# A change to a kernel

A Trainium2 kernel in raw Bass. Each change is traced through the code before it is run; then its result is given, and at the end why.

## The inputs

From the reference program:

~~~python
D_MODEL = 1024
BATCH = 1
SEQ = 256
DEPTH = 2
HEAD_DIM = 64
A_HEADS = 8
A_KV_HEADS = 2
B_GROUPS = ((128, 1), (512, 4), (2048, 16))
B_HEADS_PER_GROUP = 4
B_HEADS = len(B_GROUPS) * B_HEADS_PER_GROUP
GRID_W = 64
ROPE_THETA = 10000.0
Q_BLOCK = 128
N_EXPERTS = 16
N_GROUPS = 4
EXPERTS_PER_GROUP = N_EXPERTS // N_GROUPS
TOP_K = 2
D_EXPERT = 256
LN_EPS = 1e-5
RMS_EPS = 1e-6
DN_ALPHA = (2.0 * DEPTH) ** 0.25
DN_BETA = (8.0 * DEPTH) ** -0.25
A_Q = A_HEADS * HEAD_DIM
A_KV = A_KV_HEADS * HEAD_DIM
B_W = B_HEADS * HEAD_DIM
B_OUT = B_HEADS_PER_GROUP * HEAD_DIM
N_IN = A_Q + 2 * A_KV + 3 * B_W + 2 * D_MODEL
IN_SPLITS = (A_Q, A_Q + A_KV, A_Q + 2 * A_KV, A_Q + 2 * A_KV + B_W,
             A_Q + 2 * A_KV + 2 * B_W, A_Q + 2 * A_KV + 3 * B_W)
CHUNK = 64
N_A_LAYERS = max(1, DEPTH // 2)
N_B_LAYERS = DEPTH - N_A_LAYERS
GLA_HEADS = 4
GLA_DK = D_MODEL // 2 // GLA_HEADS
GLA_DV = D_MODEL // GLA_HEADS
GLA_GATE_RANK = 16
GLA_GATE_TAU = 16.0
DIFF_HEADS = 8
def setup_inputs(seed=0):
    out = dict(first_inputs(seed))
    for name, value in second_inputs(seed + 1).items():
        if name != "x":
            out[name + "_2"] = value
    return out
def setup_inputs(seed=0):
    import zlib
    import numpy as np
    out = dict(_drawn_inputs(seed))
    spreads = {}
    factors = {'b_ada': 3.032,
     'q_norm_g': 8.0,
     'k_norm_g': 8.0,
     'a_b_gate_2': 4.058,
     'a_g_norm_2': 7.878,
     'b_lam_k1_2': 2.88,
     'b_lam_q2_2': 64.0,
     'b_lam_k2_2': 200.0,
     'b_g_sub_2': 22.014,
     'moe_b_group_2': 7.162,
     'moe_b_router_2': 8.0}
    for name, (base, spread) in spreads.items():
        noise = np.random.default_rng([zlib.crc32(name.encode()), seed]).standard_normal(out[name].shape)
        drawn = base * np.exp(spread * noise) if base else spread * noise
        out[name] = jnp.asarray(drawn.astype(out[name].dtype))
    for name, factor in factors.items():
        out[name] = (out[name] * factor).astype(out[name].dtype)
    return out
~~~

## The kernel

This version passes the check below. Parts that the changes do not touch are left out, as marked.

~~~python
import math
from contextlib import ExitStack
import numpy as np
import concourse.bass as bass
from concourse import mybir
F32 = mybir.dt.float32
F32R = mybir.dt.float32r
BF16 = mybir.dt.bfloat16
I32 = mybir.dt.int32
ALU = mybir.AluOpType
ACT = mybir.ActivationFunctionType
AX = mybir.AxisListType.X
P = 128
T = 256
TT = T // P
D = 1024
KD = D // P
DEPTH = 2
# ... lines 19 to 23 left out
NE = 16
F_1, F_2 = 256, 512
CHUNK = 64
GH, GDK, GDV = 4, 128, 256
LR = 16
DH = 8
DDV = 128
BUCKETS, MAX_DIST = 32, 128
ALPHA = (2.0 * DEPTH) ** 0.25
# ... lines 33 to 38 left out
W = 512
# ... lines 40 to 44 left out
CAP = P // 2
# ... lines 46 to 117 left out
    def made(self, sem):
        self.own[sem.name] = self.own.get(sem.name, 0) + 1
        return self.own[sem.name]
    def seen(self, sem, n=1):
        self.others[sem.name] = self.others.get(sem.name, 0) + n
        return self.others[sem.name]
# ... lines 124 to 129 left out
def nth(j):
    return j // 4 + 1
# ... lines 132 to 163 left out
def build(nc, x, consts, vecs, cols, rows, ln_vecs, stream, rel_rows, out):
    with ExitStack() as ctx:
        def sb(name, n, parts=P):
            return ctx.enter_context(nc.sbuf_tensor(name, [parts, n], F32))
        def sb_twin(name, n, parts=P):
            at = -(-nc.sbuf_base // 32) * 32
            return sb(name, n, parts), nc.alloc_sbuf_tensor_at(f"{name}_r", [parts, n], F32R, offset=at)
        def sem(name):
            return ctx.enter_context(nc.semaphore(name))
        ring = [sb(f"ring{i}", SLOT) for i in range(RING)]
        x_sb, ln_sb = (sb(n, 2 * D) for n in ("x_sb", "ln_sb"))
        (xn_sb, xn_r), (ht_sb, ht_r), (mt_sb, mt_r) = (sb_twin(n, 2 * D) for n in ("xn_sb", "ht_sb", "mt_sb"))
        cst, vec, col = sb("cst", N_CONST + 2 * D), sb("vec", N_VECS - N_EARLY_VECS), sb("col", N_COLS - N_EARLY_COLS)
        gain_sb = cst[:, N_CONST:N_CONST + 2 * D]
        early = sb("early", SLOT)
        row, ada_acc = early[0:32, 0:N_ROWS], early[:, N_ROWS:N_ROWS + 2 * W]
        col_early = early[:, N_ROWS + 2 * W:N_ROWS + 2 * W + N_EARLY_COLS]
        vec_early = early[:, N_ROWS + 2 * W + N_EARLY_COLS:N_ROWS + 2 * W + N_EARLY_COLS + N_EARLY_VECS]
        silu_wide = cst[:, CONST["spare"][0]:CONST["spare"][0] + KD * 32]
# ... lines 183 to 189 stand in the diff
        comb_slot = sb("comb_slot", PAIRS)
        before_h, ones_h, chosen_h = (ctx.enter_context(nc.sbuf_tensor(n, [P, w], BF16))
                                      for n, w in (("before_h", P), ("ones_h", P), ("chosen_h", TT * NE)))
        CHOSEN = chosen_h[:, :].rearrange("p (t n) -> p t n", t=TT)
        overflow = ctx.enter_context(nc.sbuf_tensor("overflow", [P, 1], I32))
        neg_max, exp_sum, share = sb("neg_max", 8), sb("exp_sum", 8), sb("share", 8)
        lam = sb("lam", 8)
        route_w = sb("route_w", KD * 32)
        row_sums = sb("row_sums", 8 * 32)
        token = sb("token", 8)
        scrap = sb("scrap", DEPTH * ADA_SLOTS + 2)
        warm = sb("warm", 24)
# ... lines 202 to 208 left out
        X, XN, MT, HT = tiles(x_sb, TT), tiles(xn_sb, TT), tiles(mt_sb, KD), tiles(ht_sb, KD)
        GAIN, LNV = gain_sb.rearrange("p (a b) -> p a b", a=2), tiles(ln_sb, 2)
# ... lines 211 to 240 left out
        PB = [area[:, 12032 + 1536 * i:12032 + 1536 * (i + 1)] for i in range(2)]
# ... lines 242 to 279 left out
        work = [ctx.enter_context(nc.psum_tensor(f"work{i}", [P, W], F32)) for i in range(4)]
        acc = [ctx.enter_context(nc.psum_tensor(f"acc{i}", [P, W], F32)) for i in range(4)]
        LATE_BANKS = [acc[0], work[3]]
        FIRST_BANKS = [work[1:3], [acc[3], work[3]]]
# ... lines 284 to 286 left out
        bank_drained = [sem(f"bank_drained{i}") for i in range(4)]
        acc_filled, acc_drained = sem("acc_filled"), sem("acc_drained")
        first_loaded, inputs_loaded, tables_loaded, consts_set = (
            sem(n) for n in ("first_loaded", "inputs_loaded", "tables_loaded", "consts_set"))
        act_chain, dve_chain, pool_chain = sem("act_chain"), sem("dve_chain"), sem("pool_chain")
# ... lines 292 to 300 left out
        u_ready = sem("u_ready")
        var_ready, std_ready, xn_ready = sem("var_ready"), sem("std_ready"), sem("xn_ready")
        max_ready, prob_ready, diff_ready = sem("max_ready"), sem("prob_ready"), sem("diff_ready")
        qk_ready, mt_ready = sem("qk_ready"), sem("mt_ready")
        logit_ready, comb_ready = sem("logit_ready"), sem("comb_ready")
        xt_flipped, ht_by_act, raw_taken = (sem(n) for n in ("xt_flipped", "ht_by_act", "raw_taken"))
        parts_summed, parts_by_act, logits_summed, logits_made, scores_made = (
# ... lines 308 to 314 stand in the diff
            sem(n) for n in ("sel_ready", "gathered", "xg_by_act", "xg_by_dve"))
        comb_summed, comb_slot_ready, place_spread, back_ready = (
            sem(n) for n in ("comb_summed", "comb_slot_ready", "place_spread", "back_ready"))
        silu_ready, act_ready, act_flipped, act_t_ready = (
            sem(n) for n in ("silu_ready", "act_ready", "act_flipped", "act_t_ready"))
        half_summed, y_hi_ready, y_lo_ready = (
            sem(n) for n in ("half_summed", "y_hi_ready", "y_lo_ready"))
        def overflow_sems(name):
            return dict((what, sem(f"{name}_{what}")) for what in (
                "rest_ready", "steps_done", "comb_spread", "loaded", "summed", "silu", "product", "act"))
# ... lines 325 to 346 left out
        def _(pool):
# ... lines 348 to 364 left out
            def ada(l, i):
# ... lines 366 to 372 left out
                for half in (SLOT // 2, SLOT // 4):
                    pool.wait_ge(pool_chain, n_chain[0] + 1)
                    n_chain[0] += 1
                    pool.tensor_tensor(w[:, 0:half], w[:, 0:half], w[:, half:2 * half], ALU.add).then_inc(pool_chain, 1)
# ... lines 377 to 379 left out
                pool.tensor_tensor(a, w[:, 0:W], w[:, W:2 * W], ALU.add).then_inc(ada_by_pool, 1)
# ... lines 381 to 383 left out
            def low_part(number):
                pool.wait_ge(x_hi_ready, TT * number + 1)
                pool.tensor_tensor(X_LO[:, 0, :], XN[:, 0, :], X_HI[:, 0, :], ALU.subtract).then_inc(x_lo_ready, 1)
# ... lines 387 to 401 left out
        def _(pe):
            C = Counts()
            J = Jobs()
# ... lines 405 to 411 left out
            def natural(dst, src, w, c0, n, t, last=None, ks=range(KD)):
                for k in ks:
                    part_transposed(k)
                    ins = pe.matmul(dst, src[:, k, t * P:(t + 1) * P], w[:, k, c0:c0 + n],
                                    start=k == 0, stop=k == KD - 1)
                if last is not None:
                    ins.then_inc(last, 1)
# ... lines 419 to 431 left out
            def begin():
                j = J.take()
                if j >= 4:
                    pe.wait_ge(bank_drained[j % 4], nth(j - 4))
# ... lines 436 to 447 left out
            def flip_rows(t, half, ready):
                sums, count = ready
                pe.wait_ge(sums, count + 2 * t + half + 1)
                for k in range(4):
                    c = (4 * half + k) * P
                    ins = pe.transpose(acc[t + 2 * half][:, k * P:(k + 1) * P], X[:, t, c:c + P], ident)
# ... lines 454 to 456 left out
            def two_flipped(s, c0, src=HT, last_use=False):
                j, bank, filled = begin()
                w = slot(s)[:, :].rearrange("p (k n) -> p k n", k=KD)
                ins = flipped(bank[:, 0:T], src, w, c0)
                flipped(bank[:, T:2 * T], src, w, c0 + P, filled)
                if last_use:
                    release(s)
            def one_natural(s, c0, n, t, src=HT, last_use=False):
                j, bank, filled = begin()
                w = slot(s)[:, :].rearrange("p (k n) -> p k n", k=KD)
                natural(bank[:, 0:n], src, w, c0, n, t, filled)
                if last_use:
                    release(s)
            def release(s):
                j = J.j - 1
# ... lines 472 to 492 stand in the diff
                            if sum_rows and n == 0:
                                j, bank, filled = begin()
                                pe.wait_ge(rows_split, C.seen(rows_split))
                                pe.matmul(bank[:, 0:4 * 32], ones[:, :], PB[0][:, 1024:1152], start=True, stop=True).then_inc(filled, 1)
# ... lines 497 to 515 left out
            def wait_acc_free():
                if acc_groups[0]:
                    pe.wait_ge(acc_drained, 4 * acc_groups[0])
            def moe(number, fc):
                rest = REST[number]
                s0, per_pair = SLOTS[MOE_NAMES[number]], pair_slots(fc)
                ks = KD // fc
# ... lines 523 to 550 left out
                def up(p):
# ... lines 552 to 559 left out
                    for q in range(fc):
# ... lines 561 to 567 left out
                        for kk in range(ks):
# ... lines 569 to 573 left out
                            for half in range(2 * fc * P // W):
                                for e in range(2):
                                    at = (p % 2 * 2 + e) * CAP
# ... lines 577 to 579 left out
                def spread_places(b):
                    for i in range(2):
                        for t in range(TT):
                            at = (2 * b + i) * 2 * CAP
# ... lines 584 to 597 left out
                def scatter(p, ns=range(2)):
                    for n in ns:
                        pe.wait_ge(y_lo_ready, 2 * (before_pairs + p) + n + 1)
                        for t in range(TT):
# ... lines 602 to 604 left out
                            if p == PAIRS - 1:
                                ins.then_inc(acc_filled, 1)
# ... lines 607 to 635 left out
                def all_tokens():
# ... lines 637 to 658 left out
                    with pe.Fori(0, PAIRS * steps) as i:
# ... lines 660 to 664 left out
                        ins.then_inc(rest["summed"], 1)
# ... lines 666 to 727 left out
            def ada_finish(l, n, parts):
                pe.wait_ge(fill_drained[parts % 3], parts // 3 + 1)
# ... lines 730 to 758 left out
            for l in range(DEPTH):
# ... lines 760 to 836 left out
                def values(v, p, first, last, diagonal=False):
                    bank = acc[3]
                    for kt in range(TT):
                        at, n = (kt * P, P) if diagonal else (0, T)
# ... lines 841 to 892 left out
                for back in range(1, 5):
                    pe.wait_ge(bank_drained[(J.j - back) % 4], nth(J.j - back))
# ... lines 895 to 974 left out
            pe.wait_ge(bank_drained[j % 4], nth(j))
# ... lines 976 to 1033 left out
            for back in range(1, 5):
                pe.wait_ge(bank_drained[(v_jobs - back) % 4], nth(v_jobs - back))
# ... lines 1036 to 1062 left out
            ready = (acc_drained, 4 * acc_groups[0])
# ... lines 1064 to 1090 left out
            def flip_diff(p):
                pe.wait_ge(diff_ready, C.seen(diff_ready))
                flip_head(0, acc[2])
                flip_head(1, acc[3]).then_inc(flip_ready, 1)
# ... lines 1095 to 1097 left out
            def values_diff(p):
                j, bank, filled = begin()
                for e in range(2):
                    h = 2 * p + e
                    for qt in range(TT):
                        for kt in range(qt + 1):
                            o, at = (e * TT + qt) * DDV, (kt + qt) * P
                            ins = pe.matmul(bank[:, o:o + DDV], PT2[e][:, at:at + P],
                                            V2[:, kt, h * DDV:(h + 1) * DDV], start=kt == 0, stop=kt == qt)
                ins.then_inc(filled, 1)
            def flip_half(i):
                jobs = [begin() for _ in range(2)]
                for t in range(TT):
                    pe.wait_ge(half_ready, 2 * i + t + 1)
                    for kk, (j, bank, filled) in enumerate(jobs):
                        for k in range(2):
                            c = (4 * i + 2 * kk + k) * P
                            ins = pe.transpose(bank[:, k * T + t * P:k * T + (t + 1) * P], XN[:, t, c:c + P], ident)
                        if t == TT - 1:
                            ins.then_inc(filled, 1)
                transposed_jobs.extend((bank_drained[j % 4], nth(j)) for j, _, _ in jobs)
            def out_half(n, t, half, ks=None):
                w = weights(SLOTS["diff_out"] + n)
                for k in ks or range(4 * half, 4 * half + 4):
                    part_transposed(k)
                    ins = pe.matmul(acc[2 * n + t][:, :], MT[:, k, t * P:(t + 1) * P], w[:, k, :], start=k == 0, stop=k == KD - 1)
                if k == KD - 1:
                    ins.then_inc(acc_filled, 1)
            def wait_taken(first):
                for back in range(1, 3):
                    pe.wait_ge(bank_drained[(first - back) % 4], nth(first - back))
            values_half(0, 0)
            flip_tokens(1)
            await_tokens()
            head_pair_half(0, 0)
            head_pair_half(0, 1)
            qk_0 = J.j
# ... lines 1135 to 1140 left out
            qk_1 = J.j
# ... lines 1142 to 1147 left out
            qk_2 = J.j
# ... lines 1149 to 1165 left out
            v_1 = J.j
# ... lines 1167 to 1175 left out
            flipped_3 = J.j
            out_half(0, 0, 0)
            out_half(0, 1, 0)
            wait_taken(flipped_3)
            values_diff(3)
            out_half(1, 0, 0)
            out_half(1, 1, 0)
            flip_half(1)
            ready = (acc_drained, 4 * acc_groups[0])
            for t in range(TT):
                for n in range(2):
                    if t:
                        out_half(n, t, 1, range(4, 6))
                        if n:
                            route_part(0)
                            flip_rows(1, 0, ready)
                            out_half(n, t, 1, range(6, KD - 1))
                            fold_part(20, 0)
                        else:
                            for half in range(2):
                                flip_rows(0, half, ready)
                        out_half(n, t, 1, range(KD - 1 if n else 6, KD))
                        release_by_sum(SLOTS["diff_out"] + n, 2 * t + n + 1)
                    else:
                        out_half(n, t, 1)
            acc_groups[0] += 1
            route_logits(20, ready)
            moe(3, F_2 // P)
        @block.sync
        def _(sp):
# ... lines 1206 to 1210 left out
            sp.dma_start(X, x.rearrange("(t p) d -> p t d", p=P)).then_inc(inputs_loaded, 16)
# ... lines 1212 to 1220 left out
            for s in range(N_FIRST, N_SLOTS):
# ... lines 1222 to 1226 left out
                elif first_of_span(s):
                    sp.wait_ge(acc_filled, 4 * (2 * sum(s >= SLOTS[name] for name in MOE_NAMES) - 1))
# ... lines 1229 to 1233 left out
            for t in range(TT):
                sp.wait_ge(out_ready, t + 1)
                sp.dma_start(out[t * P:(t + 1) * P, :], X[:, t, :]).then_inc(out_stored, 16)
            sp.wait_ge(out_stored, 16 * TT)
        @block.scalar
        def _(act):
            C = Counts()
            J = Jobs()
# ... lines 1242 to 1249 left out
            def copy_out(dst, n=W, parts=(0, P), func=ACT.Copy, scale=1.0, src=None):
                j = J.take()
                act.wait_ge(bank_filled[j % 4], nth(j))
                src = work[j % 4][parts[0]:parts[1], 0:n] if src is None else src(work[j % 4])
                act.activation(dst, src, func, scale=scale).then_inc(bank_drained[j % 4], 1)
# ... lines 1255 to 1257 left out
            def by_parity(dst):
                return dict(dst=dst.rearrange("p a (r i) -> p a r i", r=2),
                            src=lambda b: b[:, :].rearrange("p (a i r) -> p a r i", a=2, r=2))
            def table_for(func):
                at = warms[0]
# ... lines 1263 to 1277 left out
            def root(n, scale, eps):
                act.wait_ge(var_ready, C.seen(var_ready))
                act.activation(std[:, 0:n], std[:, 0:n], ACT.Sqrt, bias=const(eps), scale=scale).then_inc(std_ready, 1)
            def norm_root(t, norms=1):
                for _ in range(norms):
                    act.wait_ge(var_ready, C.seen(var_ready))
# ... lines 1284 to 1287 left out
            def take_raw(t):
                for half in range(2):
                    act.wait_ge(xt_flipped, C.seen(xt_flipped))
                    act.activation(HT[:, 4 * half:4 * half + 4, t * P:(t + 1) * P],
                                   acc[t + 2 * half][:, :].rearrange("p (k n) -> p k n", k=4), ACT.Copy).then_inc(raw_taken, 1)
# ... lines 1293 to 1297 left out
            def high_part(t):
                act.wait_ge(act_chain, C.own[act_chain.name])
                act.activation(X_HI[:, t, :], XN[:, t, :], ACT.Copy).then_inc(x_hi_ready, 1)
            def parts(t):
# ... lines 1302 to 1320 left out
            def moe(number, fc, func, scale, shift):
# ... lines 1322 to 1353 left out
                def all_tokens():
                    steps, ks = 2 * fc, KD // fc
# ... lines 1356 to 1365 left out
                    with act.Fori(0, PAIRS) as i:
                        for step in range(steps):
                            e, f = step // fc, step % fc
                            act.wait_ge(rest["steps_done"], i * steps + (TT + PAIRS + step))
                            for q in range(fc):
                                w = stream[bass.ds(i * per_pair + (s0 + q), 1), :, :].rearrange("a p (k n) -> p (a k) n", k=ks)
                                for half, dst in enumerate((ALL_GATE, ALL_UP)):
                                    o = (2 * e + half) * fc * P + f * P
                                    act.dma_start(dst[:, q * ks:(q + 1) * ks, :], w[:, :, o:o + P]).then_inc(rest["loaded"], 16)
                            w = stream[bass.ds(i * per_pair + (s0 + fc + f // 2), 1), :, :].rearrange("a p n -> p (a n)")
                            o = f % 2 * 2 * D + e * D
                            act.dma_start(ALL_DOWN, w[:, o:o + D]).then_inc(rest["loaded"], 16)
                            act.wait_ge(rest["summed"], i * steps + (step + 1))
# ... lines 1379 to 1384 left out
                if func is None:
                    act.wait_ge(logit_ready, C.seen(logit_ready))
                    act.activation(route_exp, route_exp, ACT.Exp).then_inc(exp_ready, 1)
# ... lines 1388 to 1398 left out
            def ada_out(l, n, bank, drained, count):
                part, half = n // 2, n % 2
                if part % 3 == 2:
                    act.activation(GAIN[:, part // 3, half * W:half * W + T], bank[:, 0:T], ACT.Copy).then_inc(ada_used, 1)
                    act.activation(GAIN[:, part // 3, half * W + T:(half + 1) * W], bank[:, T:W],
                                   ACT.Copy).then_inc(drained, 1)
                    return
                last_ada[0] = (drained, count)
# ... lines 1407 to 1413 left out
                ins.then_inc(drained, 1)
                if part % 3:
                    act.wait_ge(drained, count)
                    act.activation(mod_col[:, o:o + 4], mod_col[:, o:o + 4], ACT.Identity, bias=const("one")).then_inc(act_chain, 1)
                    C.made(act_chain)
            def ada_after_in(l, b):
                for (layer, n), at in zip(ADA_IN_MIXER[l], ADA_SUMMED_AFTER_IN[l]):
# ... lines 1421 to 1423 left out
                    act.wait_ge(bank_filled[j % 4], nth(j))
                    ada_out(layer, n, work[j % 4], bank_drained[j % 4], nth(j))
            fills = [0]
            def fill():
# ... lines 1428 to 1430 left out
                return acc[i % 3], fill_drained[i % 3], i // 3 + 1
            def ada_take(s, n):
                bank, drained, _ = fill()
                a = ada_acc[:, (n % 2) * W:(n % 2 + 1) * W]
                act.activation(a[:, 0:T], bank[:, 0:T], ACT.Copy).then_inc(slot_used[RING_BANK[s]], 1)
                act.activation(a[:, T:W], bank[:, T:W], ACT.Copy).then_inc(drained, 1)
# ... lines 1437 to 1450 left out
            for l in range(DEPTH):
# ... lines 1452 to 1459 left out
                act.wait_ge(bank_filled[j % 4], nth(j))
                kv = work[j % 4][:, :].rearrange("p (a b) -> p a b", a=2)
                act.activation(VN[:, :, 0:128], kv[:, :, 128:256], ACT.Copy)
                act.activation(QKP[:, :, 512:640], kv[:, :, 0:128], ACT.Copy).then_inc(bank_drained[j % 4], 1)
# ... lines 1464 to 1481 left out
                def gate(i):
# ... lines 1483 to 1486 left out
                    bank, drained, _ = fill()
                    if i % 2 == 0:
                        act.activation(SIG[:, 2 * i:2 * i + 2, :], bank[:, :].rearrange("p (a b) -> p a b", a=2), ACT.Copy)\
                           .then_inc(drained, 1)
                    else:
                        s = SLOTS[f"gate{i // 2}_{l}"]
                        act.activation(SIG[:, 2 * i, :], bank[:, 0:T], ACT.Copy).then_inc(slot_used[RING_BANK[s]], 1)
                        act.activation(SIG[:, 2 * i + 1, :], bank[:, T:2 * T], ACT.Copy).then_inc(drained, 1)
# ... lines 1495 to 1561 left out
            act.wait_ge(bank_drained[(J.j - 1) % 4], nth(J.j - 1))
# ... lines 1563 to 1585 left out
            def take_o(t):
                act.wait_ge(o_ready, t + 1)
                act.activation(XN[:, t, 0:W], acc[2][:, :], ACT.Copy)
                act.activation(XN[:, t, W:D], acc[3][:, :], ACT.Copy).then_inc(o_taken, 1)
            def head_root(t):
                act.wait_ge(var_ready, C.seen(var_ready))
# ... lines 1592 to 1619 left out
            def exps_diff():
                for e in range(2):
# ... lines 1622 to 1627 left out
                    ins.then_inc(exp_ready, 1)
            def take_flipped_diff():
                act.wait_ge(flip_ready, C.seen(flip_ready))
                act.activation(PT2[1], acc[3][:, 0:3 * P], ACT.Copy).then_inc(pt_by_act, 1)
            def take_values_diff(p):
                j = J.take()
                act.wait_ge(bank_filled[j % 4], nth(j))
                act.activation(XN[:, :, 2 * p * DDV:2 * (p + 1) * DDV].rearrange("p t (e d) -> p e t d", e=2),
                               work[j % 4][:, :].rearrange("p (e t d) -> p e t d", e=2, t=TT), ACT.Copy)\
                   .then_inc(bank_drained[j % 4], 1)
            def half_root(i):
                act.wait_ge(var_ready, C.seen(var_ready))
# ... lines 1640 to 1666 left out
            J.take()
            j = J.take()
            act.wait_ge(bank_filled[j % 4], nth(j))
            act.activation(PT2[1], work[j % 4][:, 0:3 * P], ACT.Copy).then_inc(bank_drained[j % 4], 1)
            take_values_diff(3)
            half_root(1)
            for kk in range(2, 4):
                copy_out(**pairs(MT[:, 2 * kk:2 * kk + 2, :]), scale=lam[:, 4:5])
# ... lines 1675 to 1680 left out
        def _(dve):
            C = Counts()
            J = Jobs()
            acc_seen = [0]
            dve.wait_ge(first_loaded, 16 * N_FIRST)
            dve.wait_ge(consts_set, 2)
            def skip(n):
                for _ in range(n):
                    J.take()
            def inverse_root(n):
# ... lines 1691 to 1704 stand in the diff
                dve.reciprocal(rstd[:, t:t + 1], std[:, t:t + 1]).then_inc(dve_chain, 1)
                dve.wait_ge(dve_chain, C.made(dve_chain))
            def normalised(t):
                for n in range(2):
                    part = slice(n * W, (n + 1) * W)
                    dve.tensor_scalar(XN[:, t, part], X[:, t, part], mean_var[:, 2 * t:2 * t + 1], rstd[:, t:t + 1],
# ... lines 1711 to 1713 left out
            def full_norm(t):
                dve.scalar_tensor_tensor(XN[:, t, :], X[:, t, :], mean_var[:, 2 * t:2 * t + 1], LNV[:, 0, :],
# ... lines 1716 to 1719 left out
                dve.scalar_tensor_tensor(X[:, t, :], XN[:, t, :], rstd[:, t:t + 1], LNV[:, 1, :],
                                         ALU.mult, ALU.add).then_inc(done, 1)
                dve.wait_ge(done, C.made(done))
            def row_norm(t):
                if t == 0:
                    dve.wait_ge(ln_loaded, C.seen(ln_loaded, 16))
                dve.scalar_tensor_tensor(X[:, t, :], X[:, t, :], mean_var[:, 2 * t:2 * t + 1], LNV[:, 0, :],
                                         ALU.subtract, ALU.mult).then_inc(dve_chain, 1)
                dve.wait_ge(dve_chain, C.made(dve_chain))
                done = ln_used if t else dve_chain
# ... lines 1730 to 1746 stand in the diff
            def residual_norm(gain, then):
                order = (0, 1, 2, 3)
                for t in range(TT):
                    for n in range(2):
                        residual_part(2 * n + t, gain, order)
                        stats(t, n)
                    moments(t)
                    if then == "columns":
                        take_root(t)
                        normalised(t)
                        continue
# ... lines 1758 to 1760 left out
                    if then == "out":
                        dve.tensor_copy(scrap[:, 24 + t:25 + t], X[:, t, 0:1]).then_inc(out_ready, 1)
                        C.made(out_ready)
                    else:
                        for n in range(2):
                            stats(t, n)
                        moments(t)
                        take_root(t)
                        normalised(t)
                acc_seen[0] += 4
# ... lines 1771 to 1805 left out
            def rows_to_route(number, gain):
                two, n = gain is not None, 20 if gain is None else NE
                order = (0, 2, 1, 3)
                first = 0 if two else 4 + 2 * (number - DEPTH)
                shift = row(3 if two else first + 1, n)
                def tile_logits(t):
                    term, logits = ROW_TERM[:, t * n:(t + 1) * n], LOGITS[:, t * n:(t + 1) * n]
                    dve.wait_ge(logits_summed, TT * number + t + 1)
                    if two:
                        after(dve.scalar_tensor_tensor(term, work[1 + t][:, 0:n], token[:, t:t + 1], term, ALU.mult, ALU.add))
                    else:
                        after(dve.tensor_tensor(term, work[1 + t][:, 0:n], term, ALU.add))
                    return dve.scalar_tensor_tensor(logits, term, rstd[:, t:t + 1], shift, ALU.mult, ALU.add)
                for t in range(TT):
                    m1, r1 = mean_var[:, 2 * t:2 * t + 1], token[:, t:t + 1]
# ... lines 1821 to 1828 stand in the diff
                            j = J.take()
# ... lines 1830 to 1836 stand in the diff
                        after(dve.scalar_tensor_tensor(XN[:, t, :], X[:, t, :], m1, LNV[:, 0, :], ALU.subtract, ALU.mult))
                        dve.wait_ge(std_ready, C.seen(std_ready))
                        after(dve.reciprocal(r1, std[:, t:t + 1]))
                        after(dve.scalar_tensor_tensor(back, m1, -1.0, r1, ALU.mult, ALU.mult))
                        dve.wait_ge(xt_flipped, 4 * (2 * number + 1) + 2 * (t + 1))
                        done = ln_used if t else dve_chain
                        dve.scalar_tensor_tensor(X[:, t, :], XN[:, t, :], r1, LNV[:, 1, :], ALU.mult, ALU.add).then_inc(done, 1)
                        dve.wait_ge(done, C.made(done))
                        for half in range(2):
                            stats(t, half)
                        moments(t)
                        after(dve.scalar_tensor_tensor(term, row(0, n), back, row(2, n), ALU.mult, ALU.add))
                    after(dve.tensor_scalar(drop, m1, -1.0, None, ALU.mult))
                    if two:
                        after(dve.scalar_tensor_tensor(term, row(1, n), drop, term, ALU.mult, ALU.add))
# ... lines 1852 to 1855 left out
                acc_seen[0] += 4
                tile_logits(1).then_inc(logits_made, 1)
                dve.wait_ge(logits_made, C.made(logits_made))
            def low_part(number):
                dve.wait_ge(x_hi_ready, TT * (number + 1))
                dve.tensor_tensor(X_LO[:, 1, :], XN[:, 1, :], X_HI[:, 1, :], ALU.subtract).then_inc(x_lo_ready, 1)
# ... lines 1862 to 1865 left out
            def ranks(dst, src, a):
# ... lines 1867 to 1873 left out
                dve.tensor_reduce(dst, lead, AX, ALU.add).then_inc(dve_chain, 1)
# ... lines 1875 to 1884 left out
            def combine(scores, divisor):
# ... lines 1886 to 1889 left out
                dve.tensor_reduce(top, share, AX, ALU.add).then_inc(dve_chain, 1)
# ... lines 1891 to 1898 left out
            def route_first(l):
# ... lines 1900 to 1903 left out
                dve.tensor_tensor(sel, scores, bias[:, None, :].to_broadcast([P, TT, NE]), ALU.add).then_inc(dve_chain, 1)
                dve.wait_ge(dve_chain, C.made(dve_chain))
                ranks(by_group(rank), by_group(sel), TT * 4)
                best, two = rt(4, TT, 4), rt(5)
                dve.scalar_tensor_tensor(two, rank, 1.5, sel, ALU.is_lt, ALU.mult).then_inc(dve_chain, 1)
                dve.wait_ge(dve_chain, C.made(dve_chain))
                dve.tensor_reduce(best.rearrange("p t g -> p (t g)"), by_group(two), AX, ALU.add).then_inc(dve_chain, 1)
# ... lines 1911 to 1917 left out
            def route_second(l):
                logits = LOGITS.rearrange("p (t n) -> p t n", t=TT)
                rank = rt(5)
                dve.tensor_tensor(gl, logits[:, :, 0:4], vector_(f"b_group{l}")[:, None, :].to_broadcast([P, TT, 4]),
                                         ALU.add).then_inc(dve_chain, 1)
                dve.wait_ge(dve_chain, C.made(dve_chain))
                dve.tensor_tensor(el, logits[:, :, 4:20],
                                         vector_(f"b_router{l}")[:, None, :].to_broadcast([P, TT, NE]), ALU.add).then_inc(dve_chain, 1)
# ... lines 1926 to 1940 left out
            def combine_second():
                dve.wait_ge(exp_ready, C.seen(exp_ready))
                dve.tensor_reduce(top_g, ex[:, :, 0:4], AX, ALU.add).then_inc(dve_chain, 1)
                dve.wait_ge(dve_chain, C.made(dve_chain))
                combine(ex[:, :, 4:20], top_g)
            def experts(number, fc, scale, shift, before_combine, combine_now, between=()):
# ... lines 1947 to 1950 left out
                dve.scalar_tensor_tensor(place, work[2][:, 0:TT * NE].rearrange("p (t n) -> p t n", t=TT), 1.0, chosen,
                                         ALU.add, ALU.mult).then_inc(place_ready, 1)
# ... lines 1953 to 1979 left out
                def slot_combs(first, last, bank):
                    half = 1 if first else 0
                    dve.wait_ge(comb_summed, 2 * number + half + 1)
                    for e in range(2):
                        a = e * CAP
                        src = bank[a:a + CAP, first * 18:last * 18].rearrange("p (a b) -> p a b", b=18)[:, :, e]
# ... lines 1986 to 2008 left out
                def all_tokens():
                    steps = 2 * fc
                    over_comb = rt(8)
                    for t in range(TT):
                        dve.tensor_tensor(XN[:, t, :], X_HI[:, t, :], X_LO[:, t, :], ALU.add).then_inc(rest["rest_ready"], 1)
# ... lines 2014 to 2036 left out
            def ada(s, n):
# ... lines 2038 to 2044 left out
                for k in range(1, KD):
                    done = ada_ready if k == KD - 1 else dve_chain
                    dve.scalar_tensor_tensor(a, w[:, k, :], silu_c[:, k:k + 1], a, ALU.mult, ALU.add).then_inc(done, 1)
# ... lines 2048 to 2062 left out
            for l in range(DEPTH):
                ada_behind_in(l, 0)
                js = [J.take() for _ in range(3)]
                for j in js:
                    dve.wait_ge(bank_drained[j % 4], nth(j))
# ... lines 2068 to 2072 left out
                dve.tensor_reduce(std[:, 0:20], PB[0][:, 0:1280].rearrange("p (h d) -> p h d", d=HD), AX, ALU.add).then_inc(var_ready, 1)
                dve.wait_ge(var_ready, C.made(var_ready))
# ... lines 2075 to 2078 left out
                    dve.tensor_copy(before_h[:, :], const("before"))
# ... lines 2080 to 2122 left out
                def take_values(at):
                    dve.wait_ge(values_ready, C.seen(values_ready))
                    dve.tensor_copy(INV, acc[3][:, T:2 * T]).then_inc(dve_chain, 1)
                    dve.wait_ge(dve_chain, C.made(dve_chain))
                    if at < 4:
                        dve.tensor_tensor(OUTT[:, at, :], acc[3][:, 0:T], INV, ALU.mult).then_inc(values_taken, 1)
# ... lines 2129 to 2182 left out
                tmp = PB[0][:, 0:2 * T].rearrange("p (b t) -> p b t", b=2)
                for c in range(KD):
                    j = J.take()
                    dve.wait_ge(bank_filled[j % 4], nth(j))
                    dve.wait_ge(sig_ready, KD * l + c + 1)
                    dve.tensor_tensor(tmp, work[j % 4][:, :].rearrange("p (b t) -> p b t", b=2), sig[:, :, c, :],
                                             ALU.mult).then_inc(bank_drained[j % 4], 1)
                    dve.wait_ge(bank_drained[j % 4], nth(j))
                    dve.tensor_tensor(MT[:, c, :], tmp[:, 0, :], tmp[:, 1, :], ALU.add).then_inc(mt_ready, 1)
# ... lines 2192 to 2201 left out
            for i in range(2):
# ... lines 2203 to 2205 left out
                dve.tensor_reduce(lam[:, i:i + 1], TMP[:, 0:HD], AX, ALU.add).then_inc(done, 1)
# ... lines 2207 to 2213 left out
            for t in range(TT):
                j = J.take()
                dve.wait_ge(bank_filled[j % 4], nth(j))
# ... lines 2217 to 2219 left out
                dve.tensor_scalar(TMP[:, t * W:(t + 1) * W], z, 0.0, None, ALU.max).then_inc(bank_drained[j % 4], 1)
                dve.wait_ge(bank_drained[j % 4], nth(j))
# ... lines 2222 to 2230 left out
            for j in js:
                dve.wait_ge(bank_drained[j % 4], nth(j))
# ... lines 2233 to 2235 left out
            def grow(c):
# ... lines 2237 to 2239 left out
                for h in range(GH):
                    src = acc[h // 2][:, h % 2 * GDV:(h % 2 + 1) * GDV]
# ... lines 2242 to 2247 left out
            def squares(t):
# ... lines 2249 to 2252 left out
                dve.tensor_reduce(std[:, t * GH:(t + 1) * GH], SQ, AX, ALU.add).then_inc(var_ready, 1)
# ... lines 2254 to 2258 left out
            def gated(t, half):
                j = J.take()
                dve.wait_ge(bank_drained[j % 4], nth(j))
# ... lines 2262 to 2287 left out
            for h in range(DH):
                dve.tensor_tensor(RELB[:, h, :], RELB[:, h, :], const("visible"), ALU.add).then_inc(dve_chain, 1)
# ... lines 2290 to 2308 left out
            def difference():
                for e in range(2):
                    dve.wait_ge(exp_ready, C.seen(exp_ready))
# ... lines 2312 to 2325 left out
            def take_flipped_d():
                dve.wait_ge(flip_ready, C.seen(flip_ready))
                dve.tensor_copy(PT2[0], acc[2][:, 0:3 * P]).then_inc(pt_by_dve, 1)
            def squares_d(p, j, last):
                dve.wait_ge(bank_drained[j % 4], nth(j))
# ... lines 2331 to 2334 left out
                dve.tensor_reduce(STD2[:, :, 2 * p:2 * p + 2], SQ2, AX, ALU.add).then_inc(done, 1)
# ... lines 2336 to 2374 left out
            dve.wait_ge(bank_filled[j % 4], nth(j))
            dve.tensor_copy(PT2[0], work[j % 4][:, 0:3 * P]).then_inc(bank_drained[j % 4], 1)
# ... lines 2377 to 2435 left out
def kernel(**inputs):
# ... lines 2437 to 2444 left out
    def put_pairs(gate, up, down):
        fc = gate.shape[2] // P
        ks = KD // fc
# ... lines 2448 to 2481 left out
        half = DH * HD
# ... lines 2483 to 2523 left out
~~~

## The check

Each version is built for the chip and then run in the instruction-level simulator with its race detector on. The run must end, and the outputs must be finite and agree with the reference within bounds. A version can fail by a data race, a semaphore race, a deadlock, NaN or inf, wrong values, a read of memory that it has not written, or a refusal by the build. The simulator fills memory that was never written with NaN and refuses most reads of bytes that still belong to an earlier tile.

## Change 1, to the kernel above

~~~diff
--- before.py
+++ after.py
@@ -183,7 +183,7 @@
         mod_col = sb("mod_col", 4 * KD)
         silu_c = sb("silu_c", KD)
         ones = sb("ones", P)
-        stat = sb("stat", TT * 12)
+        stat = sb("stat", 12 + 4 * 6)
         mean_var = sb("mean_var", TT * 2)
         std, rstd = sb("std", 32), sb("rstd", 32)
         route = sb("route", 24 * TT * NE)
@@ -308,7 +308,7 @@
             sem(n) for n in ("parts_summed", "parts_by_act", "logits_summed", "logits_made", "scores_made"))
         rows_split, rows_ready, tokens_scaled = sem("rows_split"), sem("rows_ready"), sem("tokens_scaled")
         counted, place_ready, counts_read = sem("counted"), sem("place_ready"), sem("counts_read")
-        exp_ready, lse_ready = sem("exp_ready"), sem("lse_ready")
+        exp_ready, part_filled = sem("exp_ready"), sem("part_filled")
         chosen_ready, overflow_ready = sem("chosen_ready"), sem("overflow_ready")
         x_hi_ready, x_lo_ready = (sem(n) for n in ("x_hi_ready", "x_lo_ready"))
         sel_ready, gathered, xg_by_act, xg_by_dve = (
@@ -472,21 +472,27 @@
                 FREED_BY_JOB[s] = (bank_filled[j % 4], nth(j))
             def release_by_sum(s, n):
                 FREED_BY_JOB[s] = (acc_filled, 4 * acc_groups[0] + n)
+            def wait_last_bank():
+                j = max(j for j in range(J.j) if j % 4 == 3)
+                pe.wait_ge(bank_drained[3], nth(j))
             def project_out(name, src, ready, columns, sum_rows=False):
                 for t in range(TT):
                     for n in range(2):
                         w = weights(SLOTS[name] + n)
                         if t:
-                            natural(acc[2 * n + t][:, :], src, w, 0, W, t, ks=range(3))
+                            if n:
+                                wait_last_bank()
+                            natural(work[3][:, 0:T] if n else acc[t][:, :], src, w, 0, T if n else W, t, ks=range(3))
                             if n:
                                 route_part(0)
                                 flip_rows(1, 0, ready)
-                                natural(acc[2 * n + t][:, :], src, w, 0, W, t, ks=range(3, KD - 1))
+                                natural(work[3][:, 0:T], src, w, 0, T, t, part_filled, ks=range(3, KD))
                                 fold_part(columns, 0)
+                                natural(acc[3][:, T:W], src, w, T, T, t, acc_filled)
                             else:
                                 for half in range(2):
                                     flip_rows(0, half, ready)
-                            natural(acc[2 * n + t][:, :], src, w, 0, W, t, acc_filled, ks=range(KD - 1 if n else 3, KD))
+                                natural(acc[2 * n + t][:, :], src, w, 0, W, t, acc_filled, ks=range(3, KD))
                             release_by_sum(SLOTS[name] + n, 2 * t + n + 1)
                         else:
                             natural(acc[2 * n + t][:, :], src, w, 0, W, t, acc_filled)
@@ -1691,14 +1697,14 @@
                 dve.wait_ge(std_ready, C.seen(std_ready))
                 dve.reciprocal(rstd[:, 0:n], std[:, 0:n]).then_inc(dve_chain, 1)
                 dve.wait_ge(dve_chain, C.made(dve_chain))
-            def stats(t, n):
-                o = (t * 2 + n) * 6
-                dve.bn_stats(stat[:, o:o + 6], X[:, t, n * W:(n + 1) * W]).then_inc(dve_chain, 1)
+            def stats(t, n, parts=2):
+                o, w = 12 * t + n * 6, D // parts
+                dve.bn_stats(stat[:, o:o + 6], X[:, t, n * w:(n + 1) * w]).then_inc(dve_chain, 1)
                 C.made(dve_chain)
-            def moments(t):
+            def moments(t, parts=2):
                 dve.wait_ge(dve_chain, C.own[dve_chain.name])
                 dve.bn_aggr(mean_var[:, 2 * t:2 * t + 2],
-                            stat[:, t * 12:(t + 1) * 12].rearrange("p (a b) -> p a b", a=2)).then_inc(var_ready, 1)
+                            stat[:, t * 12:t * 12 + 6 * parts].rearrange("p (a b) -> p a b", a=parts)).then_inc(var_ready, 1)
                 dve.wait_ge(var_ready, C.made(var_ready))
             def take_root(t):
                 dve.wait_ge(std_ready, C.seen(std_ready))
@@ -1730,17 +1736,24 @@
                 dve.scalar_tensor_tensor(X[:, t, :], X[:, t, :], rstd[:, t:t + 1], LNV[:, 1, :],
                                          ALU.mult, ALU.add).then_inc(done, 1)
                 dve.wait_ge(done, C.made(done))
-            def residual_part(b, gain, order, summed=None):
+            def residual_part(b, gain, order, summed=None, columns=slice(0, W)):
                 n, t = b // 2, b % 2
-                dve.wait_ge(acc_filled, acc_seen[0] + order.index(b) + 1)
-                xs = X[:, t, n * W:(n + 1) * W]
+                at = slice(n * W + columns.start, n * W + columns.stop)
+                if columns.stop == W:
+                    dve.wait_ge(acc_filled, acc_seen[0] + order.index(b) + 1)
+                    drained = acc_drained
+                else:
+                    dve.wait_ge(part_filled, C.seen(part_filled))
+                    drained = dve_chain
+                bank = acc[b] if columns.stop == W else work[3]
+                xs = X[:, t, at]
                 if gain is None:
-                    dve.scalar_tensor_tensor(xs, xs, ALPHA, acc[b][:, :], ALU.mult, ALU.add).then_inc(acc_drained, 1)
-                    dve.wait_ge(acc_drained, C.made(acc_drained))
+                    dve.scalar_tensor_tensor(xs, xs, ALPHA, bank[:, columns], ALU.mult, ALU.add).then_inc(drained, 1)
+                    dve.wait_ge(drained, C.made(drained))
                 else:
-                    tmp = XN[:, t, n * W:(n + 1) * W]
-                    dve.tensor_tensor(tmp, acc[b][:, :], GAIN[:, gain, n * W:(n + 1) * W], ALU.mult).then_inc(acc_drained, 1)
-                    dve.wait_ge(acc_drained, C.made(acc_drained))
+                    tmp = XN[:, t, at]
+                    dve.tensor_tensor(tmp, bank[:, columns], GAIN[:, gain, at], ALU.mult).then_inc(drained, 1)
+                    dve.wait_ge(drained, C.made(drained))
                     done = dve_chain if summed is None else summed
                     dve.scalar_tensor_tensor(xs, xs, ALPHA, tmp, ALU.mult, ALU.add).then_inc(done, 1)
                     dve.wait_ge(done, C.made(done))
@@ -1821,8 +1834,18 @@
                     back, drop, both = token[:, 2 + t:3 + t], token[:, 4 + t:5 + t], token[:, 6 + t:7 + t]
                     term = ROW_TERM[:, t * n:(t + 1) * n]
                     for half in range(2):
+                        if number < 3 and t and half:
+                            residual_part(3, gain, order, None, slice(0, T))
+                            stats(t, 2, 4)
+                            residual_part(3, gain, order, u_ready if two else None, slice(T, W))
+                            stats(t, 3, 4)
+                            continue
                         residual_part(2 * half + t, gain, order, u_ready if two else None)
-                        stats(t, half)
+                        if number < 3 and t:
+                            stats(t, 0, 4)
+                            stats(t, 1, 4)
+                        else:
+                            stats(t, half)
                         if t == 1 and half == 0:
                             tile_logits(0)
                         if two and t == 0 and half == 0:
@@ -1830,7 +1853,7 @@
                             dve.wait_ge(bank_filled[j % 4], nth(j))
                             dve.tensor_copy(row_sums[:, 0:4 * 32], work[j % 4][:, 0:4 * 32]).then_inc(bank_drained[j % 4], 1)
                             dve.wait_ge(bank_drained[j % 4], nth(j))
-                    moments(t)
+                    moments(t, 4 if number < 3 and t else 2)
                     if two:
                         if t == 0:
                             dve.wait_ge(ln_loaded, C.seen(ln_loaded, 16))
~~~

### Trace

1. Hunks, in order.
- `stat` goes from 24 to `12 + 4 * 6` = 36 fp32 columns.
- The semaphore name `lse_ready` becomes `part_filled`; the number of semaphores is unchanged.
- On PE, `wait_last_bank` is new. In `project_out` at t=1, n=1, columns 0:256 go to `work[3]` (signal `part_filled`) and columns 256:512 to `acc[3][:, T:W]` (signal `acc_filled`).
- On DVE, `stats` and `moments` take `parts`.
- `residual_part` takes `columns`, and picks its bank and semaphore from them.
- `rows_to_route` with `number < 3` and t=1 uses four quarter statistics and two residual pieces for bank 3.

2. Indices of `stat`. For t=0, `o = 12*0 + n*6` gives 0 and 6. For t=1 with `parts=4`, o is 12, 18, 24, 30, and the last slice ends at 36, the new width. X columns are `n * w` with w=256: 0, 256, 512, 768, so all 1024 columns are covered once. `moments(1, 4)` reads `stat[:, 12:36]` as (4, 6), all four just written, and waits first on `C.own[dve_chain]`. The four counts are equal, so mean and variance are those of the whole row. The later `stats(t, half)` and `moments(t)` in the non-`two` path use the default 2: columns 12:24 rewritten and read. That is consistent, and the growth is 48 bytes per partition.

3. Does the matmul order give correct sums? At t=1, n=0: `acc[t]` is `acc[1]`, the same as `acc[2 * n + t]`. Steps k=0..2 come first, with start at k=0; then the flips of tile 0; then k=3..7 inside the `else`, with stop and `acc_filled`. At n=1: k=0..2 into `work[3][:, 0:T]` with c0=0, n=T=256; then `route_part(0)` and `flip_rows(1, 0, ready)`; then k=3..7 with `part_filled` on k=7. The last group runs all eight k into `acc[3][:, T:W]` with c0=256, start at k=0, stop at k=7. Output widths match the weight columns, and the two groups lie in separate banks, so neither `first_mm` clears the other's bits.

4. Counts on `acc_filled`: t=0 gives banks 0 and 2, t=1 gives bank 1 and then bank 3, matching `order = (0, 2, 1, 3)`. There are still four increments. `release_by_sum` for n=1 names count 4, which comes after both uses of that weight slot. The Trainium skill states that matmuls complete in program order, so the earlier reads of the slot by the `work[3]` group are finished by then as well.

5. Is `work[3]` free when k=0 starts? `wait_last_bank` finds the largest job below `J.j` with remainder 3 and waits for `nth(j)` on `bank_drained[3]`. For example, job 11 gives nth = 3, the third drain of that bank. The `sum_rows` job is taken at t=0, n=0, so it is included if it lands on bank 3. Its drain on DVE follows `residual_part(0, ...)`, which needs only acc_filled count 1, already issued. No cycle forms there.

6. Can a later user of `work[3]` overwrite it before DVE reads it? The drain of this use is on `dve_chain`, which `begin` never watches. However, `flip_rows(1, 1, ready)` waits for `count + 2*1 + 1 + 1` = count + 4. With gain, the fourth increment is `u_ready` from the second piece; without gain it is `acc_drained` from the second piece. DVE issues the second piece only after `dve.wait_ge(drained, C.made(drained))` of the first, so the fourth increment implies that `work[3]` has been read. PE work behind that flip is therefore ordered. The call of `flip_rows(1, 1, ...)` itself lies in omitted lines, presumably in `route_logits`.

7. What lies between the k pieces? `route_part(0)` runs with the `work[3]` group open, and `fold_part(columns, 0)` runs after that group is summed but before DVE reads `work[3]`, since `tile_logits(0)` comes first on DVE. `LATE_BANKS = [acc[0], work[3]]` names this bank. If indexed by tile, tile 0 uses `acc[0]`, and `work[3]` belongs to tile 1, after the flip in step 6. The bodies are omitted, so this stays a residual risk, not a finding. `tile_logits(0)` reads `work[1]`, a different bank.

8. The residual pieces. Piece one has `columns.stop` = 256, not W, so it waits `part_filled` (1, 2, 3 for numbers 0, 1, 2), reads `work[3][:, 0:256]`, and uses X, XN and GAIN columns `at` = 512:768. Piece two has stop = 512, waits acc_filled at `order.index(3) + 1` = 4, and reads `acc[3][:, 256:512]` with `at` = 768:1024. Each instruction has one PSUM input, the rest in SBUF, as VectorE permits. `summed=None` on piece one sends its completion to `dve_chain`, so `u_ready` rises once for the block and PE's counts hold. `acc_drained` still rises four times per group.

9. Is `part_filled` matched by number? Number 3 uses `out_half`, which has no `part_filled`, and the DVE guard `number < 3` excludes it. Numbers 0 to 2 must each come through `project_out`; the call sites are omitted, but `sum_rows` and `columns` fit both gain and no-gain callers. Default callers of `residual_part`, such as `residual_norm`, get `slice(0, W)`, so bank `acc[b]` and `acc_drained` as before.

10. Is there a cycle among PE, ACT and DVE? PE's `flip_rows(1, 0)` needs count + 3, which is DVE's `residual_part(1)`, waiting on acc_filled 3, signalled before. DVE's next stop is `tile_logits(0)`, needing `logits_summed`, which by its place comes from `fold_part`. PE reaches that without needing any later DVE step that is printed. DVE then takes `part_filled`, already issued before the fold, and then acc_filled 4. The chain is linear.

11. WAR on `acc[3]`: its second half is written after the fold, while `flip_rows(1, 1)` writes `acc[3]` only after count + 4. `flip_rows(1, 0)` writes `acc[1]`, read by DVE before its third increment. This is ordered. `lse_ready` has no printed use; an omitted use would stop the build, but nothing shown suggests one.

12. Weighing: no printed line fails. The riskiest new access is DVE's read of `work[3]` outside the job counts. Its front is closed by `pe.wait_ge(bank_drained[3], nth(j))` plus `part_filled`, its back by the count + 4 wait in `flip_rows`. The remaining doubt is which bank the omitted `route_part(0)` and `fold_part` use; a clash there would show as a bank conflict or wrong values. The forecast is that the version passes.

Verdict before the run: it passes the check (chance of passing: 77 in 100).

### Result

The version passed the check.

## Why change 1 passed

A near version failed with a data race:

~~~text
PsumBankConflict: PSUM bank conflict (core 0): DVE READ(acc3) and the earlier PE WRITE(acc3) both use PSUM bank 7, partitions 0-31, and nothing orders them: the earlier instruction is PE instruction #679 and engine DVE is only synchronized with PE instructions through #671.
Prior Instruction I-1002 :  PE Matmult out=[dt.float32@acc3_set+256:[[512, 128], [1, 256]]] in=[dt.float32@ring1_set+3840:[[4096, 128], [1, 256]], dt.float32@mt_sb_set+1920:[[2048, 128], [1, 128]]] start_tensor_calc=False stop_tensor_calc=True tile_size=(128, 128) tile_position=(0, 0)  update:S[acc_filled]++1
[cut]
~~~

From that version to this one (the hunks that bear on the fault; 2 others are left out):

~~~diff
--- before.py
+++ after.py
@@ -473,4 +473,7 @@
             def release_by_sum(s, n):
                 FREED_BY_JOB[s] = (acc_filled, 4 * acc_groups[0] + n)
+            def wait_last_bank():
+                j = max(j for j in range(J.j) if j % 4 == 3)
+                pe.wait_ge(bank_drained[3], nth(j))
             def project_out(name, src, ready, columns, sum_rows=False):
                 for t in range(TT):
@@ -478,9 +481,11 @@
                         w = weights(SLOTS[name] + n)
                         if t:
-                            natural(acc[2 * n + t][:, 0:T if n else W], src, w, 0, T if n else W, t, ks=range(3))
+                            if n:
+                                wait_last_bank()
+                            natural(work[3][:, 0:T] if n else acc[t][:, :], src, w, 0, T if n else W, t, ks=range(3))
                             if n:
                                 route_part(0)
                                 flip_rows(1, 0, ready)
-                                natural(acc[3][:, 0:T], src, w, 0, T, t, part_filled, ks=range(3, KD))
+                                natural(work[3][:, 0:T], src, w, 0, T, t, part_filled, ks=range(3, KD))
                                 fold_part(columns, 0)
                                 natural(acc[3][:, T:W], src, w, T, T, t, acc_filled)
@@ -1118,12 +1123,11 @@
                             ins.then_inc(filled, 1)
                 transposed_jobs.extend((bank_drained[j % 4], nth(j)) for j, _, _ in jobs)
-            def out_half(n, t, half, ks=None, columns=slice(0, W)):
+            def out_half(n, t, half, ks=None):
                 w = weights(SLOTS["diff_out"] + n)
                 for k in ks or range(4 * half, 4 * half + 4):
                     part_transposed(k)
-                    ins = pe.matmul(acc[2 * n + t][:, columns], MT[:, k, t * P:(t + 1) * P], w[:, k, columns],
-                                    start=k == 0, stop=k == KD - 1)
+                    ins = pe.matmul(acc[2 * n + t][:, :], MT[:, k, t * P:(t + 1) * P], w[:, k, :], start=k == 0, stop=k == KD - 1)
                 if k == KD - 1:
-                    ins.then_inc(part_filled if columns.stop < W else acc_filled, 1)
+                    ins.then_inc(acc_filled, 1)
             def wait_taken(first):
                 for back in range(1, 3):
@@ -1188,16 +1192,14 @@
                 for n in range(2):
                     if t:
+                        out_half(n, t, 1, range(4, 6))
                         if n:
-                            out_half(n, t, 1, range(4, 6), slice(0, T))
                             route_part(0)
                             flip_rows(1, 0, ready)
-                            out_half(n, t, 1, range(6, KD), slice(0, T))
+                            out_half(n, t, 1, range(6, KD - 1))
                             fold_part(20, 0)
-                            out_half(n, t, 1, range(4, KD), slice(T, W))
                         else:
-                            out_half(n, t, 1, range(4, 6))
                             for half in range(2):
                                 flip_rows(0, half, ready)
-                            out_half(n, t, 1, range(6, KD))
+                        out_half(n, t, 1, range(KD - 1 if n else 6, KD))
                         release_by_sum(SLOTS["diff_out"] + n, 2 * t + n + 1)
                     else:
@@ -1744,11 +1746,12 @@
                     dve.wait_ge(part_filled, C.seen(part_filled))
                     drained = dve_chain
+                bank = acc[b] if columns.stop == W else work[3]
                 xs = X[:, t, at]
                 if gain is None:
-                    dve.scalar_tensor_tensor(xs, xs, ALPHA, acc[b][:, columns], ALU.mult, ALU.add).then_inc(drained, 1)
+                    dve.scalar_tensor_tensor(xs, xs, ALPHA, bank[:, columns], ALU.mult, ALU.add).then_inc(drained, 1)
                     dve.wait_ge(drained, C.made(drained))
                 else:
                     tmp = XN[:, t, at]
-                    dve.tensor_tensor(tmp, acc[b][:, columns], GAIN[:, gain, at], ALU.mult).then_inc(drained, 1)
+                    dve.tensor_tensor(tmp, bank[:, columns], GAIN[:, gain, at], ALU.mult).then_inc(drained, 1)
                     dve.wait_ge(drained, C.made(drained))
                     done = dve_chain if summed is None else summed
@@ -1832,5 +1835,5 @@
                     term = ROW_TERM[:, t * n:(t + 1) * n]
                     for half in range(2):
-                        if t and half:
+                        if number < 3 and t and half:
                             residual_part(3, gain, order, None, slice(0, T))
                             stats(t, 2, 4)
~~~

The easiest place to break is DVE's first-piece read while PE still sums the second. DVE runs `residual_part(3, gain, order, None, slice(0, T))` after `part_filled`, and nothing makes it wait for the `acc[3][:, T:W]` group that PE issues after `fold_part`. What keeps this right is `natural(work[3][:, 0:T], src, w, 0, T, t, part_filled, ks=range(3, KD))` with `bank = acc[b] if columns.stop == W else work[3]`: the read and the concurrent write use different banks.

The near version put both halves in `acc[3]`. Its message names DVE reading acc3, PSUM bank 7, against PE #679, which writes acc3 at +256 and carries `acc_filled`, while DVE is synchronized only through #671. Disjoint columns do not help. The rule, from the message and the PSUM page, is that ordering is needed per bank and quadrant. The pair likely lies in `project_out`; the near `out_half` with `slice(T, W)` has the same shape, and this version returns number 3 to a single `acc_filled`.

Borrowing `work[3]` is guarded in front by `pe.wait_ge(bank_drained[3], nth(j))`. Behind, `flip_rows(1, 1, ready)` waits for count + 4, reached only after DVE has read `work[3]`; its call site is not printed.

The trace in hindsight. The forecast was right. Steps 3 and 8 hold the deciding fact: the two groups lie in separate banks and DVE reads piece one from `work[3]`. Step 3 used the separation only against `first_mm` clearing bits; the sharper risk, DVE reading one half of a bank while PE writes the other, was not named. Recounted numbers hold: 36 columns of `stat`, count + 3 and count + 4, `nth(11)` = 3, four `acc_filled` increments. One clause is false: step 2 places the later `stats(t, half)` and `moments(t)` in the non-`two` path, but they stand under `if two:`; its conclusion holds, since they use the default 2 and rewrite columns 12:24 before reading them. 

Step 6 rested on an unprinted call of `flip_rows(1, 1, ...)`, step 7 on the omitted `route_part`, `fold_part` and a guess about `LATE_BANKS`, step 9 on omitted call sites, step 11 on no hidden use of `lse_ready`. The pass settles these doubts for the simulator only; on a chip: not run.

To carry over. When a PSUM result is split so that a reader starts on one half while PE still sums the other, check that the halves lie in different banks, since disjoint columns of one bank still collide. Then check the borrowed bank's last drain before it and the wait that holds back its next writer.
